# A change to a kernel

A Trainium2 kernel in raw Bass. Each change is traced through the code before it is run; then its result is given, and at the end why.

## The inputs

From the reference program:

~~~python
D_MODEL = 2048
BATCH = 1
SEQ = 256
DEPTH = 1
CHUNK = 64
Q_BLOCK = 128
N_MEM = 256
EPS = 1e-6
MLA_HEADS = 16
Q_LORA_RANK = 512
KV_LORA_RANK = 512
QK_NOPE_DIM = 128
QK_ROPE_DIM = 64
V_HEAD_DIM = 128
ROPE_BASE = 10000.0
MLA_WIDTH = MLA_HEADS * V_HEAD_DIM
MLSTM_HEADS = 8
MLSTM_QK_DIM = 128
MLSTM_V_DIM = 256
MLSTM_CONV = 4
MLSTM_QK_WIDTH = MLSTM_HEADS * MLSTM_QK_DIM
MLSTM_V_WIDTH = MLSTM_HEADS * MLSTM_V_DIM
CROSS_HEADS = 4
CROSS_HEAD_DIM = 128
CROSS_WIDTH = CROSS_HEADS * CROSS_HEAD_DIM
D_FF = 5632
FFN_CONV = 3
IN_SPLITS = (Q_LORA_RANK, KV_LORA_RANK, QK_ROPE_DIM,
             MLSTM_QK_WIDTH, MLSTM_QK_WIDTH, MLSTM_V_WIDTH, MLSTM_HEADS, MLSTM_HEADS, MLSTM_V_WIDTH,
             D_MODEL, D_MODEL)
IN_WIDTH = (Q_LORA_RANK + KV_LORA_RANK + QK_ROPE_DIM + 2 * MLSTM_QK_WIDTH + MLSTM_V_WIDTH
            + 2 * MLSTM_HEADS + MLSTM_V_WIDTH + 2 * D_MODEL)
kernel_name = "hybrid_mla_mlstm_gated_streaming_layer"
~~~

The reference program's inputs, by name, type and shape:

~~~text
x: float32 [1, 256, 2048]
mem: float32 [1, 256, 2048]
positions: int32 [1, 256]
g_mix: float32 [1, 2048]
w_in: float32 [1, 2048, 11344]
g_qa: float32 [1, 512]
w_qb: float32 [1, 512, 3072]
g_kva: float32 [1, 512]
w_kvb: float32 [1, 512, 4096]
g_qn_nope: float32 [1, 128]
g_qn_pe: float32 [1, 64]
g_kn_nope: float32 [1, 128]
g_kn_pe: float32 [1, 64]
conv_qk: float32 [1, 4, 2048]
b_if: float32 [1, 16]
g_hnorm: float32 [1, 8, 256]
p_a: float32 [1, 2048, 2048]
p_b: float32 [1, 2048, 2048]
w_out: float32 [1, 2048, 2048]
g_cross: float32 [1, 2048]
g_mem: float32 [1, 2048]
wq_c: float32 [1, 2048, 512]
wk_c: float32 [1, 2048, 512]
wv_c: float32 [1, 2048, 512]
g_cq: float32 [1, 128]
g_ck: float32 [1, 128]
wo_c: float32 [1, 512, 2048]
g_ffn: float32 [1, 2048]
w_up: float32 [1, 2048, 11264]
conv_ffn: float32 [1, 3, 11264]
b_conv_ffn: float32 [1, 11264]
w_down: float32 [1, 5632, 2048]
~~~

## The kernel

This version passes the check below. Parts that the changes do not touch are left out, as marked.

~~~python
import math
import numpy as np
from contextlib import ExitStack
import concourse.bass as bass
from concourse import mybir
F32 = mybir.dt.float32
F32R = mybir.dt.float32r
BF16 = mybir.dt.bfloat16
I32 = mybir.dt.int32
ALU = mybir.AluOpType
ACT = mybir.ActivationFunctionType
AX_X = mybir.AxisListType.X
P = 128
D = 2048
T = 256
TT = T // P
KC = D // P
HALF_ROOT = math.sqrt(0.5)
EPS = 1e-6
LORA = 512
LC = LORA // P
MLA_HEADS = 16
PAIRS = MLA_HEADS // 2
NOPE, ROPE = 128, 64
# ... lines 25 to 31 left out
FC = D_FF // P
CHUNK = 64
BLK = 512
NBLK = D // BLK
KPB = KC // 2
SLOTS = 4
N_NARROW = 2
G_QA = 0
G_NARROW = G_QA + KPB
G_KV = G_NARROW + N_NARROW
G_QK = G_KV + KPB
G_MLA = G_QK + KPB
MLA_PER = 2 + 2 + KPB
# ... lines 45 to 56 left out
DOWN_PER = 8
DOWN_ITER = FC * 2 // DOWN_PER
# ... lines 59 to 65 stand in the diff
    COLS[_name] = _at
    _at += _n
NCOLS = _at
class Pos:
    def __init__(self, base, j=0, per=0):
        self.base, self.j, self.per = base, j, per
    def n(self, c):
        return self.base + c if self.per == 0 else self.per * self.j + (self.base + c)
    def slot(self, c):
# ... lines 75 to 82 stand in the diff
            return ctx.enter_context(nc.sbuf_tensor(name, shape, dt))
        made = {}
        def sem(name):
            if name not in made:
                made[name] = ctx.enter_context(nc.semaphore(name))
            return made[name]
# ... lines 89 to 95 left out
            return res
        cols = sb("cols", [P, NCOLS])
# ... lines 98 to 104 stand in the diff
        a_tok = sb("a_tok", [P, TT, 8])
        e_tok = sb("e_tok", [P, TT, 8])
        w_raw = sb("w_raw", [P, SLOTS, 1024])
        w_hi = sb("w_hi", [P, SLOTS, 1024], F32R)
        w_lo = sb("w_lo", [P, SLOTS, 1024], F32R)
# ... lines 110 to 118 left out
        y_a, y_b, qa_t, kv_t, mem_t = rb["y_a"], rb["y_b"], rb["qa_t"], rb["kv_t"], rb["mem_t"]
        mem_tok, mem_n, ck, cv, cq, c_sq, c_p, c_pt, h_ff = (
            rb[n] for n in ("mem_tok", "mem_n", "ck", "cv", "cq", "c_sq", "c_p", "c_pt", "h_ff"))
        DV1 = ML_DV + 1
# ... lines 123 to 129 stand in the diff
             ("kpe", [P, 2, T], F32), ("ncm", [8, T], F32), ("cos_g", [P, TT, ROPE], F32),
             ("sin_g", [P, TT, ROPE], F32),
             ("gq", [P, 2, T], F32), ("gk", [P, 2, T], F32), ("gp", [P, T], F32),
             ("q_tok", [P, TT, 2, P], F32), ("k_tok", [P, TT, 2, P], F32),
             ("pe_n", [P, TT, 2, ROPE], F32), ("pe_tok", [P, TT, 2, ROPE], F32), ("pe_b", [P, TT, 2, ROPE], F32),
# ... lines 135 to 141 stand in the diff
             ("mg", [P, TT, BLK], F32)],
            [("x_pad", [P, 4096], F32), ("yc", [P, 4, 2, T], F32R), ("x_pad2", [P, 2048], F32),
             ("x_tok", [P, TT, D], F32), ("x_sq", [P, TT, BLK], F32)],
# ... lines 145 to 153 stand in the diff
                            "x_tok", "ua", "ub", "xa", "xb", "h_st", "r_diag", "r_bc"))
# ... lines 155 to 162 stand in the diff
            return a.rearrange("p t (h d) -> p t h d", h=2)
        ps = ctx.enter_context(nc.psum_tensor("ps", [P, 8, BLK], F32))
        GEMM, ATT = 0, 4
        STORES = [(half, t, n) for half in range(2) for t in range(TT) for n in range(2)]
        landed = [sem(f"landed{i}") for i in range(SLOTS)]
        hi_made, lo_made, w_used = sem("hi_made"), sem("lo_made"), sem("w_used")
        def col(name, i=0, rows=slice(0, P)):
            c = COLS[name] + i
            return cols[rows, c:c + 1]
# ... lines 172 to 180 left out
        def qk_bank(i):
            return GEMM + 2 * (i % 2)
# ... lines 183 to 202 stand in the diff
                sp.dma_start(w_raw[:, g % SLOTS, :], stream[g]).then_inc(landed[g % SLOTS], 16)
            for i, (half, t, n) in enumerate(STORES):
                c0 = (2 * half + n) * BLK
                sp.wait_ge(sem("out_made"), i + 1)
                sp.dma_start(out[t * P:(t + 1) * P, c0:c0 + BLK], x_tok[:, t, c0:c0 + BLK]
                             ).then_inc(sem("stored"), 16)
# ... lines 209 to 219 stand in the diff
            for t in range(TT):
                pool.dma_start(mem_tok[:, t, :], mem[t * P:(t + 1) * P, :]).then_inc(sem(f"mem_landed{t}"), 16)
            pool.wait_ge(sem("mg_lo"), 2 * NBLK)
            for t in range(TT):
# ... lines 224 to 233 stand in the diff
                        b_hi, b_lo = (w[:, s, k * BLK:(k + 1) * BLK] for w in (w_hi, w_lo))
                        o = ps[:, banks + t, :]
                        pe.matmul(o, a_hi, b_hi, start=(kc == 0), stop=False)
                        pe.matmul(o, a_hi, b_lo, start=False, stop=False)
                        mm = pe.matmul(o, a_lo, b_hi, start=False, stop=(kc == last_kc))
                mm.then_inc(w_used, 1)
# ... lines 240 to 275 left out
            def transposed_pair(n, src, i):
                if i >= 4:
                    pe.wait_ge(sem("norm_lo"), KC * n + 2 * (i - 3))
                for k in range(2):
                    for t in range(TT):
                        kc = 2 * i + k
                        mm = pe.transpose(ps[:, ATT + i % 4, k * T + t * P:k * T + (t + 1) * P],
                                          src[:, t, kc * P:(kc + 1) * P], ident)
                mm.then_inc(sem("norm_T"), 1)
            def normed(n):
# ... lines 286 to 310 stand in the diff
                for k in range(8):
# ... lines 312 to 317 stand in the diff
                    if i == 1 and b == 0:
                        pe.wait_ge(sem("lat_lo"), LC)
                    for k in range(2):
                        for t in range(TT):
                            kc = 2 * b + k
                            mm = pe.transpose(ps[:, ATT + 2 + b, k * T + t * P:k * T + (t + 1) * P],
                                              lat_tok[:, i, t, kc * P:(kc + 1) * P], ident)
# ... lines 325 to 330 stand in the diff
                    pe.wait_ge(sem("kpg_made"), 1)
                    pe.matmul(ps[0:ROPE, ATT + 1, T:2 * T], rot[0:ROPE, 0:ROPE], kpx[:, 1, :], start=True, stop=True,
                              skip_group_check=True).then_inc(sem("kp_rot"), 1)
                if c == 4:
                    latent_T(0)
            for c in range(KPB):
# ... lines 337 to 345 left out
                if c == 2:
                    pe.wait_ge(sem("rope_g"), 2)
                    for i in range(2):
                        for t in range(TT):
                            at = (2 * i + t) * ROPE
# ... lines 351 to 356 left out
            def mla_pass(pos, it, filler):
# ... lines 358 to 426 left out
                for h in range(2):
                    o = ps[:, A3, h * T:(h + 1) * T]
                    pe.matmul(o, v_pair[:, 0, h, :], prt[:, h, 0:T], start=(h == 0), stop=False,
                              skip_group_check=True)
# ... lines 431 to 438 left out
            def mlstm_pass(pos, j, bank):
# ... lines 440 to 442 left out
                for i in range(2):
                    q_all = qk[:, bass.ds(2 * j + i, 1), :]
                    q_late = qk[:, bass.ds(2 * j + i, 1), P:T]
                    pe.matmul(ps[:, ATT + i, 0:T], k_st[:, i, 0:P], q_all, start=True, stop=True,
                              skip_group_check=True)
                    mm = pe.matmul(ps[:, ATT + i, T:T + P], k_st[:, i, P:T], q_late, start=True, stop=True,
# ... lines 449 to 455 stand in the diff
                pe.wait_ge(sem("ml_p"), 2 * j + 2)
                for i in range(2):
                    v0, v1 = (v_aug[:, t, bass.ds(2 * j + i, 1), :] for t in range(TT))
# ... lines 459 to 541 left out
                pe.wait_ge(sem("norm_lo"), KC + max(KC - 4, 2 * (c + 1)))
# ... lines 543 to 606 left out
                        pe.wait_ge(sem("r_diag"), 2 * TT)
# ... lines 608 to 640 left out
        def _(act):
            def split(pos, c):
                if pos.per == 0 and pos.base + c + SLOTS >= G_END:
                    return
                s = pos.slot(c)
                act.wait_ge(landed[s], pos.landed(c + SLOTS))
                act.wait_ge(w_used, pos.n(c) + 1)
                act.activation(w_hi[:, s, :], w_raw[:, s, :], ACT.Copy).then_inc(hi_made, 1)
            def norm_begin(n, src, scratch, ready):
                for t in range(TT):
                    act.wait_ge(*ready[t])
                    act.activation(scratch[:, t, :], src[:, t, :], ACT.Square, accum_out=tiny[:, t:t + 1]
                                   ).then_inc(sem("norm_ss"), 1)
                norm_scale(n, src, scratch)
            def norm_scale(n, src, scratch):
# ... lines 656 to 666 stand in the diff
                                   scale=col(gain, kc)).then_inc(sem("norm_hi"), 1)
            def block_hi(pre, n, bank, gain):
                for b in range(2):
                    act.wait_ge(sem(pre + "_T"), 2 * n + b + 1)
                    for k in range(2):
                        kc = 4 * n + 2 * b + k
                        act.activation(u[:, kc, 0, :], ps[:, bank + b, k * T:(k + 1) * T], ACT.Copy,
                                       scale=col(gain, kc)).then_inc(sem(pre + "_hi"), 1)
            def block_squares(pre, n, at):
                cols_n = slice(n * BLK, (n + 1) * BLK)
                for t in range(TT):
# ... lines 678 to 682 left out
                    act.activation(x_sq[:, t, :], x_tok[:, t, cols_n], ACT.Square,
                                   accum_out=tiny[:, at + NBLK * t + n:at + NBLK * t + n + 1]
# ... lines 685 to 712 stand in the diff
                                   accum_out=tiny[:, 8 + 2 * i + t:9 + 2 * i + t]).then_inc(sem("lat_ss"), 1)
                act.wait_ge(sem("lat_mv"), i + 1)
                act.activation(tiny[:, 16 + 2 * i:18 + 2 * i], tiny[:, 12 + 2 * i:14 + 2 * i], ACT.Sqrt
# ... lines 716 to 718 left out
                for t in range(TT):
                    act.activation(lat_tok[:, i, t, :], ps[:, bank + t, :], ACT.Copy,
                                   scale=tiny[:, 20 + 2 * i + t:21 + 2 * i + t]).then_inc(sem("lat_n"), 1)
            def latent_hi(i, dst, gain):
                for b in range(2):
                    act.wait_ge(sem("lat_T"), 2 * i + b + 1)
                    for k in range(2):
                        kc = 2 * b + k
                        act.activation(dst[:, kc, 0, :], ps[:, ATT + 2 + b, k * T:(k + 1) * T], ACT.Copy,
                                       scale=col(gain, kc)).then_inc(sem("lat_hi"), 1)
# ... lines 729 to 737 stand in the diff
            act.activation(kpx[:, 2, :], gp[0:ROPE, :], ACT.Copy).then_inc(sem("kpx_made"), 1)
            act.activation(kpx[:, 0, :], gp[0:ROPE, :], ACT.Square).then_inc(sem("kpx_made"), 1)
            act.activation(zi8[:], gp[64:72, :], ACT.Copy).then_inc(sem("z8"), 1)
            act.activation(zf8[:], gp[96:104, :], ACT.Copy).then_inc(sem("z8"), 1)
            for c in range(KPB):
                split(pos, G_KV + c)
                if c == 0:
                    act.wait_ge(sem("f_made"), 1)
                    act.activation(g8a[:], zf8[:], ACT.Abs).then_inc(sem("ls_act"), 1)
                    act.wait_ge(sem("ls_act"), 1)
                    act.activation(g8b[:], g8a[:], ACT.Exp, scale=-1.0).then_inc(sem("ls_act"), 1)
# ... lines 749 to 761 left out
            for c in range(KPB):
# ... lines 763 to 767 left out
                if c == 3:
                    act.wait_ge(sem("rope_T"), 1)
                    for i, dst in enumerate((cos_g, sin_g)):
                        act.activation(dst[:], ps[:, ATT + 1, 2 * i * ROPE:2 * (i + 1) * ROPE].rearrange(
                            "p (t d) -> p t d", t=TT), ACT.Copy).then_inc(sem("tables"), 1)
                if c == 4:
                    latent_hi(1, kv_t, "g_kva")
            def conv_first(i):
                act.wait_ge(sem("z_made"), i + 1)
# ... lines 777 to 783 stand in the diff
                act.activation(prt[:], ps[:, ATT:ATT + 2, 0:384], ACT.Square).then_inc(sem("sqq_made"), 1)
                act.preload_act_table_set("natural_log_exp_and_others")
# ... lines 786 to 790 left out
                act.activation(y[:, :, 0:4], y[:, :, 0:4], ACT.Exp, scale=-0.5).then_inc(sem("rms_y"), 1)
                split(pos, 3)
                act.activation(pr[:, :, 0:T], ps[:, ATT + 2:ATT + 4, 0:T], ACT.Square).then_inc(sem("sqk_made"), 1)
                act.activation(v_pair[:], heads(ps[:, ATT + 2:ATT + 4, T:2 * T]), ACT.Copy).then_inc(sem("v_made"), 1)
# ... lines 795 to 797 left out
                act.activation(y[:, :, 4:6], y[:, :, 4:6], ACT.Exp, scale=-0.5).then_inc(sem("rms_y"), 1)
                split(pos, 4)
# ... lines 800 to 805 stand in the diff
                split(pos, 7)
                scores = (ATT + 3, ATT + 1)
                act.wait_ge(sem("neg_max"), it + 1)
                for h in range(2):
                    for t in range(TT):
                        n = 2 * h + t
                        act.activation(pr[:, h, t * P:t * P + (t + 1) * P],
                                       ps[:, scores[h], t * P:t * P + (t + 1) * P], ACT.Exp,
                                       bias=tiny[:, 28 + n:29 + n], scale=MLA_SCALE,
                                       accum_out=tiny[:, 32 + n:33 + n]).then_inc(sem("p_exp"), 1)
# ... lines 816 to 818 left out
                act.activation(prt[:, 1, :], ps[:, ATT + 2, 0:384], ACT.Copy).then_inc(sem("pt_1"), 1)
# ... lines 820 to 825 left out
                if filler == "v":
                    for t in range(TT):
                        act.activation(v_aug[:, t, bass.ds(2 * (it - 3), 2), 0:ML_DV],
                                       ps[:, GEMM + t, :].rearrange("p (h d) -> p h d", h=2), ACT.Copy,
                                       scale=r_x0[:, t:t + 1])
                act.wait_ge(sem("attended"), it + 1)
# ... lines 832 to 843 stand in the diff
                    act.activation(sig[:, t, :], ps[:, bank + t, :], ACT.Sigmoid, scale=r_x0[:, t:t + 1]).then_inc(sem("sig_made"), 1)
            act.wait_ge(sem("attended"), PAIRS)
# ... lines 846 to 852 left out
            def mlstm_pass(pos, j, bank):
# ... lines 854 to 877 left out
                for i in range(2):
                    act.wait_ge(sem("yb_T"), 2 * j + (i + 1))
                    for half in range(2):
                        n = 2 * i + half
                        act.activation(y_b[:, bass.ds(4 * j + n, 1), 0, :],
                                       ps[:, ATT + 2 + i, half * T:(half + 1) * T], ACT.Copy,
                                       scale=dcol("g_hnorm", 4 * j + n)).then_inc(sem("yb_hi"), 1)
# ... lines 885 to 1062 left out
        def _(dve):
            TTo, TS, STT = dve.tensor_tensor, dve.tensor_scalar, dve.scalar_tensor_tensor
            steps = 0
            def step(ins):
                nonlocal steps
                steps += 1
                ins.then_inc(sem("dve_step"), 1)
                dve.wait_ge(sem("dve_step"), steps)
            def split(pos, c):
                if pos.per == 0 and pos.base + c + SLOTS >= G_END:
                    return
                s = pos.slot(c)
# ... lines 1075 to 1081 stand in the diff
                dve.wait_ge(sem("norm_r"), n + 1)
                TS(scratch[:, 0, :], src[:, 0, :], tiny[:, 6:7], None, ALU.mult).then_inc(sem("norm_xn0"), 1)
            def norm_pair(n, dst, gain, i):
                dve.wait_ge(sem("norm_hi"), KC * n + 2 * i + 2)
                for k in range(2):
                    kc = 2 * i + k
                    STT(dst[:, kc, 1, :], ps[:, ATT + i % 4, k * T:(k + 1) * T], col(gain, kc),
                        dst[:, kc, 0, :].bitcast(F32), ALU.mult, ALU.subtract).then_inc(sem("norm_lo"), 1)
            def block_lo(pre, n, bank, gain):
                for b in range(2):
                    dve.wait_ge(sem(pre + "_hi"), 4 * n + 2 * b + 2)
                    for k in range(2):
                        kc = 4 * n + 2 * b + k
                        STT(u[:, kc, 1, :], ps[:, bank + b, k * T:(k + 1) * T], col(gain, kc),
# ... lines 1096 to 1147 stand in the diff
                    ).then_inc(sem("lat_mv"), 1)
                dve.wait_ge(sem("lat_rt"), i + 1)
                dve.reciprocal(tiny[:, 20 + 2 * i:22 + 2 * i], tiny[:, 16 + 2 * i:18 + 2 * i]
                               ).then_inc(sem("lat_r"), 1)
            def latent_lo(i, dst, gain):
                for b in range(2):
                    dve.wait_ge(sem("lat_hi"), 4 * i + 2 * b + 2)
                    for k in range(2):
# ... lines 1156 to 1166 stand in the diff
            dve.wait_ge(sem("kpx_made"), 2)
            TS(kpx[:, 1, :], kpx[:, 2, :], col("g_kn_pe", 0, slice(0, ROPE)), None, ALU.mult
               ).then_inc(sem("kpg_made"), 1)
            dve.wait_ge(sem("z8"), 2)
            TS(zf8[:], zf8[:], col("b_f", 0, slice(0, 8)), None, ALU.add).then_inc(sem("f_made"), 1)
            TS(zi8[:], zi8[:], col("b_i", 0, slice(0, 8)), None, ALU.add)
            for c in range(KPB):
                split(pos, G_KV + c)
                if c == 0:
                    dve.wait_ge(sem("ls_act"), 2)
                    TS(g8b[:], g8b[:], 1.0, None, ALU.add).then_inc(sem("e_plus"), 1)
# ... lines 1178 to 1229 left out
            def mla_pass(pos, it, taps=None):
# ... lines 1231 to 1292 left out
                for h in range(2):
                    for t in range(TT):
                        k = 2 * h + t
                        ins = TS(pr[:, h, t * P:t * P + (t + 1) * P], pr[:, h, t * P:t * P + (t + 1) * P],
# ... lines 1297 to 1314 left out
                TTo(y_a[:, pair_rows(it), 1, :], ps[:, ATT + 3, :].rearrange("p (h t) -> p h t", h=2),
                    y_a[:, pair_rows(it), 0, :].bitcast(F32), ALU.subtract).then_inc(sem("ya_lo"), 1)
# ... lines 1317 to 1324 left out
            dve.wait_ge(sem("attended"), PAIRS)
            def stage_m(j):
# ... lines 1327 to 1333 stand in the diff
                dve.wait_ge(sem("ml_scored"), j + 1)
                for i in range(2):
                    TS(w_ml[:, i, 0:T], ps[:, ATT + 2, i * T:(i + 1) * T],
                       a_tok[:, 0, bass.ds(2 * j + i, 1)], 0.0, ALU.add, ALU.min).then_inc(sem("ml_arg"), 1)
                    TS(w_ml[:, i, T:T + P], ps[:, ATT + 2, i * T + P:(i + 1) * T],
                       a_tok[:, 1, bass.ds(2 * j + i, 1)], 0.0, ALU.add, ALU.min).then_inc(sem("ml_arg"), 1)
                split(pos, 1)
                for i in range(2):
                    dve.wait_ge(sem("ml_w"), 2 * j + (i + 1))
                    for d in (0, T):
                        TTo(w_ml[:, i, d:d + P], w_ml[:, i, d:d + P], tri, ALU.mult).then_inc(sem("ml_tri"), 1)
# ... lines 1345 to 1368 left out
                for i in range(2):
                    for t in range(TT):
                        k = 2 * i + t
                        STT(hn[:, i, t, :], hn[:, i, t, :], tiny[:, 52 + k:53 + k],
                            sig[:, t, i * ML_DV:(i + 1) * ML_DV], ALU.mult, ALU.mult).then_inc(sem("yb_tok"), 1)
# ... lines 1374 to 1378 left out
                for i in range(2):
                    dve.wait_ge(sem("yb_hi"), 4 * j + 2 * (i + 1))
                    for half in range(2):
                        k = 2 * i + half
                        STT(y_b[:, bass.ds(4 * j + k, 1), 1, :].rearrange("p o t -> p (o t)"),
# ... lines 1384 to 1389 stand in the diff
            def merge_pass(pos, it, last):
                for c in range(KPB):
                    split(pos, c)
                dve.wait_ge(sem("sig_made"), TT * (NBLK + 1) + TT * it)
                for t in range(TT):
                    TTo(mg_a[:, t, :], ps[:, GEMM + t, :], sig[:, t, :], ALU.mult).then_inc(sem("mga"), 1)
# ... lines 1396 to 1398 left out
                for t in range(TT):
                    TTo(mg[:, t, :], ps[:, ATT + t, :], sgb[:, t, :], ALU.mult).then_inc(sem("mgb_read"), 1)
# ... lines 1401 to 1523 left out
                       ).then_inc(sem("r_diag"), 1)
# ... lines 1525 to 1608 left out
def lay_out(i):
    f = np.float32
    w_in = np.asarray(i["w_in"])[0]
    at = np.cumsum([0, 512, 512, 64, 1024, 1024, 2048, 8, 8, 2048, 2048, 2048])
# ... lines 1613 to 1661 left out
    stream = np.concatenate(chunks)
    assert stream.shape[0] == G_END
# ... lines 1664 to 1670 stand in the diff
        put(name, np.asarray(i[name])[0].reshape(LC, P).T, LC)
    for name in ("g_qn_nope", "g_kn_nope", "g_cq", "g_ck"):
# ... lines 1673 to 1678 left out
    put("inv_freq", np.tile(inv.astype(f), 4))
# ... lines 1680 to 1687 left out
    mats = np.zeros((P, 5 * P), f)
# ... lines 1689 to 1694 left out
    mats[:, 2 * P:3 * P] = 1.0 / P
    for h in range(2):
# ... lines 1697 to 1703 stand in the diff
    import concourse.bacc as bacc
    from concourse.bass_utils import run_bass_kernel_spmd
# ... lines 1706 to 1715 left out
~~~

## The check

Each version is built for the chip and then run in the instruction-level simulator with its race detector on. The run must end, and the outputs must be finite and agree with the reference within bounds. A version can fail by a data race, a semaphore race, a deadlock, NaN or inf, wrong values, a read of memory that it has not written, or a refusal by the build. The simulator fills memory that was never written with NaN and refuses most reads of bytes that still belong to an earlier tile.

## Change 1, to the kernel above

~~~diff
--- before.py
+++ after.py
@@ -59,7 +59,7 @@
 G_END = G_DOWN + FC * 2
 COLS = {}
 _at = 0
-for _name, _n in (("g_mix", KC), ("g_mem", KC), ("g_cross", KC), ("g_ffn", KC), ("g_qa", LC), ("g_kva", LC),
+for _name, _n in (("g_mem", KC), ("g_cross", KC), ("g_ffn", KC), ("g_qa", LC), ("g_kva", LC),
                   ("g_hnorm", KC), ("g_qn_nope", 1), ("g_kn_nope", 1), ("g_qn_pe", 1), ("g_kn_pe", 1),
                   ("g_qn_swap", 1), ("g_cq", 1), ("g_ck", 1), ("inv_freq", 1), ("b_i", 1), ("b_f", 1),
                   ("conv_qk", 64), ("conv_ffn", 2 * FC * 4), ("eps", 1)):
@@ -75,8 +75,9 @@
         return (self.base + c) % SLOTS
     def landed(self, c):
         uses = (self.base + c) // SLOTS + 1
-        return 16 * uses if self.per == 0 else (16 * self.per // SLOTS) * self.j + 16 * uses
-def build(nc, x, mem, positions, cols_d, mats_d, stream, out):
+        halves = 16 if (self.base + c) % SLOTS == 0 else 32
+        return 16 * uses + halves if self.per == 0 else (16 * self.per // SLOTS) * self.j + (16 * uses + halves)
+def build(nc, x, x_t, mem, positions, cols_d, mats_d, stream, out):
     ctx = ExitStack()
     with ctx:
         def sb(name, shape, dt=F32):
@@ -98,7 +99,7 @@
         mats = sb("mats", [P, 5 * P])
         ident, rot = mats[:, 0:P], mats[:, P:2 * P]
         mean_nope, mean_pe, tri = mats[:, 2 * P:3 * P], mats[:, 3 * P:4 * P], mats[:, 4 * P:5 * P]
-        ones8 = sb("ones8", [8, P])
+        ones = sb("ones", [P, P])
         q_early = sb("q_early", [P, P], BF16)
         k_late = sb("k_late", [P, P], BF16)
         tiny = sb("tiny", [P, 64])
@@ -123,7 +124,7 @@
         zv_b = TT * ML_HEADS * DV1 * 4
         zz = region(
             "zz", 16448 + 16384 + 24 * 1024,
-            [("x0_sq", [P, TT, D], F32), ("x0_pad", [P, 16], F32), ("x0_tok", [P, TT, D], F32)],
+            [("x0_t", [P, KC + KC * T], F32)],
             [("zv_pad", [P, zv_b // 4], F32), ("lat_tok", [P, 2, TT, LORA], F32), ("kpx", [ROPE, 3, T], F32),
              ("zi8", [8, T], F32), ("zf8", [8, T], F32), ("g8a", [8, T], F32), ("g8b", [8, T], F32)],
             [("v_aug", [P, TT, ML_HEADS, DV1], F32), ("qk", [P, 16, T], F32),
@@ -135,7 +136,7 @@
              ("v_pair", [P, TT, 2, P], F32), ("pr", [P, 2, 384], F32), ("prt", [P, 2, 384], F32),
              ("r0_bc", [P, 1, T], F32)],
             [("mpad", [P, zv_b // 4 + 16 * T + 5 * T], F32),
-             ("sig", [P, TT, BLK], F32), ("k_st", [P, 2, T], F32), ("m_st", [8, 2, T], F32),
+             ("sig", [P, TT, BLK], F32), ("k_st", [P, 2, T], F32), ("m_st", [P, 2, T], F32),
              ("w_ml", [P, 2, 384], F32), ("hn", [P, 2, TT, T], F32), ("junk", [P, T], F32)],
             [("mg_t", [P, KC, 2, T], F32R), ("mg_pad", [P, (zv_b + 16384 + 5120 - 32768) // 4], F32),
              ("mg_sig", [P, TT, BLK], F32), ("sgb", [P, TT, BLK], F32), ("mg_a", [P, TT, BLK], F32),
@@ -145,9 +146,9 @@
             [("ua", [P, 4, T], F32), ("ub", [P, 4, T], F32), ("xa", [P, 4, T], F32), ("xb", [P, 4, T], F32)],
             [("dpad", [P, 4096], F32), ("h_st", [P, 4, 2, T], F32R), ("r_diag", [P, TT, P], F32),
              ("r_bc", [P, 1, T], F32)])
-        (x0_sq, x0_tok, lat_tok, kpx, zi8, zf8, g8a, g8b, v_aug, qk, kpe, ncm, cos_g, sin_g, gq, gk, gp, q_tok,
+        (x0_t, lat_tok, kpx, zi8, zf8, g8a, g8b, v_aug, qk, kpe, ncm, cos_g, sin_g, gq, gk, gp, q_tok,
          k_tok, pe_n, pe_tok, pe_b, v_pair, pr, prt, r0_bc, sig, k_st, m_st, w_ml, hn, junk, mg_t, sgb, mg_a, mg, x_sq, yc, x_tok, ua, ub, xa, xb, h_st, r_diag, r_bc) = (
-            zz[n] for n in ("x0_sq", "x0_tok", "lat_tok", "kpx", "zi8", "zf8", "g8a", "g8b", "v_aug", "qk", "kpe",
+            zz[n] for n in ("x0_t", "lat_tok", "kpx", "zi8", "zf8", "g8a", "g8b", "v_aug", "qk", "kpe",
                             "ncm", "cos_g", "sin_g", "gq", "gk", "gp", "q_tok", "k_tok", "pe_n", "pe_tok", "pe_b",
                             "v_pair", "pr", "prt", "r0_bc",
                             "sig", "k_st", "m_st", "w_ml", "hn", "junk", "mg_t", "sgb", "mg_a", "mg", "x_sq", "yc",
@@ -155,8 +156,13 @@
         cos_t, sin_t = (q_tok[:, t, :, :].rearrange("p h d -> p (h d)") for t in range(TT))
         m_rms, y_rms, r_rms = tiny[:, 0:12], tiny[:, 12:24], tiny[:, 40:52]
         r0_diag = k_tok
+        x0_pairs = pr[:].rearrange("p h t -> p (h t)")
+        x0_pair, x0_sum = x0_pairs[:, 0:2 * T], x0_pairs[:, 2 * T:3 * T]
         z_qk = v_aug[:].rearrange("p t h d -> p (t h d)")[:, 12 * DV1:12 * DV1 + 4 * T].rearrange("p (m t) -> p m t", m=4)
         r_x0, eps_x0 = tiny[:, 62:64], tiny[:, 24:26]
+        XT_LANDED = [16, 32, 32, 32]
+        def x0_part(kc):
+            return x0_t[:, KC + kc * T:KC + (kc + 1) * T], x0_t[:, kc:kc + 1]
         def by_token(a):
             return a.rearrange("p (t g) -> p t g", t=TT)
         def heads(a):
@@ -183,20 +189,23 @@
         block = ctx.enter_context(nc.Block())
         @block.sync
         def _(sp):
-            sp.dma_start(ident, mats_d[:, 0:P]).then_inc(sem("ident_landed"), 16)
-            for half in range(2):
-                for t in range(TT):
-                    cs = slice(half * D // 2, (half + 1) * D // 2)
-                    sp.dma_start(x0_tok[:, t, cs], x[t * P:(t + 1) * P, cs]).then_inc(sem(f"x_landed{half}"), 16)
-                for g in (2 * half, 2 * half + 1):
-                    sp.dma_start(w_raw[:, g, :], stream[g]).then_inc(landed[g], 16)
-            turns = G_END // SLOTS - 1
+            def x_piece(i):
+                cs = slice(KC + 2 * i * T if i else 0, KC + 2 * (i + 1) * T)
+                return sp.dma_start(x0_t[:, cs], x_t[:, cs])
+            for g in range(SLOTS):
+                x_piece(g).then_inc(landed[g] if g else sem("xt_landed"), 16)
+                sp.dma_start(w_raw[:, g, :], stream[g]).then_inc(landed[g], 16)
+            for g in range(SLOTS):
+                sp.wait_ge(lo_made, g + 1)
+                x_piece(SLOTS + g).then_inc(landed[g], 16)
+                sp.dma_start(w_raw[:, g, :], stream[SLOTS + g]).then_inc(landed[g], 16)
+            turns = G_END // SLOTS - 2
             with sp.Fori(0, turns) as j:
                 for g in range(SLOTS):
-                    sp.wait_ge(lo_made, SLOTS * j + (g + 1))
+                    sp.wait_ge(lo_made, SLOTS * j + (SLOTS + g + 1))
                     sp.wait_ge(landed[g], 16)
                     sp.dma_start(w_raw[:, g, :],
-                                 stream[bass.ds(SLOTS * j + (SLOTS + g), 1)].rearrange("o p n -> p (o n)")
+                                 stream[bass.ds(SLOTS * j + (2 * SLOTS + g), 1)].rearrange("o p n -> p (o n)")
                                  ).then_inc(landed[g], 16)
             for g in range(G_END - G_END % SLOTS, G_END):
                 sp.wait_ge(lo_made, g - SLOTS + 1)
@@ -209,11 +218,39 @@
             sp.wait_ge(sem("stored"), 16 * NBLK * TT)
         @block.gpsimd
         def _(pool):
-            pool.dma_start(cols[:, 0:KC], cols_d[:, 0:KC]).then_inc(sem("g_mix_landed"), 16)
-            pool.wait_ge(sem("x_landed0"), 32)
-            pool.dma_start(cols[:, KC:], cols_d[:, KC:]).then_inc(sem("cols_landed"), 16)
-            pool.dma_start(mats[:, P:], mats_d[:, P:]).then_inc(sem("mats_landed"), 16)
-            pool.dma_start(gq[:, 0, :].bitcast(I32), positions.partition_broadcast(P)).then_inc(sem("pos_landed"), 16)
+            pool.wait_ge(landed[3], 32)
+            pool.dma_start(mats[:], mats_d).then_inc(sem("consts_landed"), 16)
+            pool.dma_start(cols[:], cols_d).then_inc(sem("consts_landed"), 16)
+            pool.dma_start(gq[:, 0, :].bitcast(I32), positions.partition_broadcast(P)).then_inc(sem("consts_landed"), 16)
+            angle, term = prt[:, 0, 0:T], prt[:, 1, 0:T]
+            done = 0
+            def ang(ins):
+                nonlocal done
+                done += 1
+                ins.then_inc(sem("angles"), 1)
+                pool.wait_ge(sem("angles"), done)
+            pool.wait_ge(sem("consts_landed"), 48)
+            TWO_PI = 2 * np.pi
+            c1 = 6.28125
+            c2 = float(np.floor((TWO_PI - c1) * 2 ** 20) / 2 ** 20)
+            c3 = float(TWO_PI - c1 - c2)
+            BIG = 1.5 * 2.0 ** 23
+            PI_IN = 3.1415925
+            ang(pool.tensor_copy(gq[:, 1, :], gq[:, 0, :].bitcast(I32)))
+            ang(pool.tensor_scalar(gq[:, 1, :], gq[:, 1, :], col("inv_freq"), None, ALU.mult))
+            ang(pool.tensor_scalar(angle, gq[:, 1, :], float(1.0 / TWO_PI), BIG, ALU.mult, ALU.add))
+            ang(pool.tensor_scalar(angle, angle, BIG, None, ALU.subtract))
+            ang(pool.tensor_scalar(term, angle, -c1, None, ALU.mult))
+            ang(pool.tensor_tensor(gk[:, 0, :], term, gq[:, 1, :], ALU.add))
+            ang(pool.tensor_scalar(term, angle, -c2, None, ALU.mult))
+            ang(pool.tensor_tensor(gk[:, 0, :], term, gk[:, 0, :], ALU.add))
+            ang(pool.tensor_scalar(term, angle, -c3, None, ALU.mult))
+            ang(pool.tensor_tensor(gk[:, 0, :], term, gk[:, 0, :], ALU.add))
+            ang(pool.tensor_scalar(angle, gk[:, 0, :], float(np.pi / 2), -TWO_PI, ALU.is_gt, ALU.mult))
+            ang(pool.tensor_scalar(term, gk[:, 0, :], float(np.pi / 2), None, ALU.add))
+            ang(pool.tensor_tensor(gk[:, 1, :], term, angle, ALU.add))
+            ang(pool.tensor_scalar(gk[:, 1, :], gk[:, 1, :], -PI_IN, PI_IN, ALU.max, ALU.min))
+            pool.tensor_scalar(gk[:, 0, :], gk[:, 0, :], -PI_IN, PI_IN, ALU.max, ALU.min).then_inc(sem("angles"), 1)
             pool.wait_ge(sem("kpe_made"), 3)
             pool.dma_start(kpe[ROPE:2 * ROPE, 1, :], kpe[0:ROPE, 0, :]).then_inc(sem("kpe_copied"), 16)
             pool.wait_ge(w_used, G_WOUT)
@@ -224,10 +261,11 @@
                 pool.dma_start(x_tok[:, t, :], x[t * P:(t + 1) * P, :]).then_inc(sem(f"x_again{t}"), 16)
         @block.tensor
         def _(pe):
-            def by_tokens(pos, c, act, kc0, last_kc, banks):
+            def by_tokens(pos, c, act, kc0, last_kc, banks, half_ready=False):
                 s = pos.slot(c)
-                pe.wait_ge(lo_made, pos.n(c) + 1)
                 for k in range(2):
+                    if k or not half_ready:
+                        pe.wait_ge(lo_made, pos.n(c) + 1)
                     kc = kc0 + k
                     for t in range(TT):
                         a_hi, a_lo = (act[:, kc, half, t * P:(t + 1) * P] for half in (0, 1))
@@ -286,25 +324,20 @@
                 pe.wait_ge(sem("norm_xn0"), n)
                 pe.wait_ge(sem("norm_xn1"), n)
             pos = Pos(0)
-            pe.wait_ge(sem("ident_landed"), 16)
-            pe.wait_ge(sem("x_landed0"), 32)
-            for i in range(4):
-                transposed_pair(0, x0_tok, i)
+            pe.wait_ge(sem("x0_steps"), 1)
+            for i in range(16):
+                zero = y_a[:, 0, :, :].rearrange("p h t -> p (h t)")
+                pe.matmul(ps[:, ATT + 3, :], zero[:, 0:P], zero, start=True, stop=True)
             for c in range(KPB):
                 pe.wait_ge(sem("norm_lo"), 2 * (c + 1))
-                by_tokens(pos, G_QA + c, u, 2 * c, KC - 1, GEMM)
                 if c == 0:
-                    pe.wait_ge(sem("x_landed1"), 32)
-                if c < 4:
-                    transposed_pair(0, x0_tok, 4 + c)
+                    pe.wait_ge(sem("x0_steps"), 2)
+                by_tokens(pos, G_QA + c, u, 2 * c, KC - 1, GEMM, half_ready=(c == 0))
             def spread(diag, bank):
                 for t in range(TT):
                     mm = pe.matmul(ps[:, bank, t * P:(t + 1) * P], mean_nope, diag[:, t, :], start=True, stop=True,
                                    skip_group_check=True)
                 mm.then_inc(sem("r_spread"), 1)
-            pe.wait_ge(sem("mats_landed"), 16)
-            pe.wait_ge(sem("r_diag"), TT)
-            spread(r0_diag[:, :, 0, :], ATT + 1)
             for c in range(N_NARROW):
                 sl = pos.slot(G_NARROW + c)
                 pe.wait_ge(lo_made, G_NARROW + c + 1)
@@ -312,6 +345,11 @@
                     kc = 8 * c + k
                     mm = feature_tile(ps[:, ATT, 0:T], sl, k * P, (k + 1) * P, u, kc, kc == 0, kc == KC - 1)
                 mm.then_inc(w_used, 1)
+            pe.wait_ge(sem("x0_steps"), 3)
+            for t in range(TT):
+                mm = pe.matmul(ps[:, ATT + 1, t:t + 1], x0_sum[:, t * P:(t + 1) * P], ones[:, 0:1], start=True,
+                               stop=True, skip_group_check=True)
+            mm.then_inc(sem("norm_ms"), 1)
             def latent_T(i):
                 pe.wait_ge(sem("lat_n"), TT * (i + 1))
                 for b in range(2):
@@ -325,6 +363,10 @@
                     mm.then_inc(sem("lat_T"), 1)
             for c in range(KPB):
                 by_tokens(pos, G_KV + c, u, 2 * c, KC - 1, GEMM + 2)
+                if c == 0:
+                    pe.wait_ge(sem("consts_landed"), 48)
+                    pe.wait_ge(sem("r_diag"), TT)
+                    spread(r0_diag[:, :, 0, :], ATT + 1)
                 if c == 2:
                     pe.wait_ge(sem("kpx_made"), 2)
                     pe.matmul(ps[0:ROPE, ATT + 1, 0:T], mean_pe[0:ROPE, 0:ROPE], kpx[:, 0, :], start=True, stop=True)
@@ -449,7 +491,7 @@
                                    skip_group_check=True)
                 if j:
                     pe.wait_ge(sem("yb_lo"), 4 * j - 2)
-                mm = pe.matmul(ps[:, ATT + 2, :], ones8[:], m_st[:].rearrange("p h t -> p (h t)"), start=True,
+                mm = pe.matmul(ps[:, ATT + 2, :], ones[:], m_st[:].rearrange("p h t -> p (h t)"), start=True,
                                stop=True).then_inc(sem("ml_scored"), 1)
                 for c in (1, 2, 3):
                     by_tokens(pos, c, u, 2 * c, KC - 1, bank)
@@ -656,11 +698,11 @@
                 act.wait_ge(sem("norm_mv"), n + 1)
                 act.activation(tiny[:, 4:6], tiny[:, 2:4], ACT.Sqrt).then_inc(sem("norm_rt"), 1)
                 act.wait_ge(sem("norm_r"), n + 1)
-                act.wait_ge(sem("norm_ss"), TT * min(n + 1, 3))
+                act.wait_ge(sem("norm_ss"), 4 + TT)
                 act.activation(scratch[:, 1, :], src[:, 1, :], ACT.Copy, scale=tiny[:, 7:8]
                                ).then_inc(sem("norm_xn1"), 1)
             def norm_pair(n, dst, gain, i):
-                act.wait_ge(sem("norm_T"), KC // 2 * n + i + 1)
+                act.wait_ge(sem("norm_T"), i + 1)
                 for k in range(2):
                     kc = 2 * i + k
                     act.activation(dst[:, kc, 0, :], ps[:, ATT + i % 4, k * T:(k + 1) * T], ACT.Copy,
@@ -685,28 +727,38 @@
                                    ).then_inc(sem(pre + "_ss"), 1)
             def wout_bank(n):
                 return GEMM + 2 * (1 - n % 2)
-            def first_split(g):
-                act.wait_ge(landed[g], 16)
-                act.activation(w_hi[:, g, :], w_raw[:, g, :], ACT.Copy).then_inc(hi_made, 1)
-            def x0_squares(t):
-                act.wait_ge(sem("x_landed0"), 32)
-                act.wait_ge(sem("x_landed1"), 32)
-                act.activation(x0_sq[:, t, :], x0_tok[:, t, :], ACT.Square, accum_out=tiny[:, t:t + 1]
-                               ).then_inc(sem("norm_ss"), 1)
+            def x0_high(i):
+                for k in range(2):
+                    kc = 2 * i + k
+                    a, g = x0_part(kc)
+                    act.activation(u[:, kc, 0, :], a, ACT.Copy, scale=g).then_inc(sem("norm_hi"), 1)
             pos = Pos(0)
-            act.wait_ge(sem("g_mix_landed"), 16)
+            act.preload_act_table_set("natural_log_exp_and_others")
             for g in range(SLOTS):
-                norm_pair(0, u, "g_mix", g)
-                first_split(g)
+                if g == 0:
+                    act.wait_ge(sem("xt_landed"), 16)
+                else:
+                    act.wait_ge(landed[g], 32)
+                x0_high(g)
+                if g == 0:
+                    act.wait_ge(landed[0], 16)
+                    act.activation(w_hi[:, 0, 0:BLK], w_raw[:, 0, 0:BLK], ACT.Copy).then_inc(sem("half_hi"), 1)
+                    act.activation(w_hi[:, 0, BLK:], w_raw[:, 0, BLK:], ACT.Copy).then_inc(hi_made, 1)
+                else:
+                    act.activation(w_hi[:, g, :], w_raw[:, g, :], ACT.Copy).then_inc(hi_made, 1)
             for c in range(KPB):
                 if c < 4:
-                    norm_pair(0, u, "g_mix", 4 + c)
+                    act.wait_ge(landed[c], 48 if c == 0 else 64)
+                    x0_high(4 + c)
                 split(pos, G_QA + c)
-                if c in (1, 2):
-                    x0_squares(c - 1)
-                if c == 4:
-                    act.wait_ge(sem("norm_mv"), 1)
-                    act.activation(tiny[:, 4:6], tiny[:, 2:4], ACT.Sqrt).then_inc(sem("norm_rt"), 1)
+                if 2 <= c < 6:
+                    act.wait_ge(sem("norm_lo"), 4 * (c - 1))
+                    part = x0_t[:, KC + 4 * (c - 2) * T:KC + 4 * (c - 1) * T]
+                    act.activation(part, part, ACT.Square).then_inc(sem("norm_ss"), 1)
+            for c in range(N_NARROW):
+                split(pos, G_NARROW + c)
+            act.wait_ge(sem("norm_mv"), 1)
+            act.activation(tiny[:, 4:6], tiny[:, 2:4], ACT.Sqrt).then_inc(sem("norm_rt"), 1)
             def latent(i, bank):
                 for t in range(TT):
                     act.activation(lat_tok[:, i, t, :], ps[:, bank + t, :], ACT.Square,
@@ -729,9 +781,7 @@
             latent(0, GEMM)
             act.wait_ge(sem("r_spread"), 1)
             act.activation(r0_bc[:, 0, :], ps[:, ATT + 1, 0:T], ACT.Copy).then_inc(sem("r_bc"), 1)
-            for c in range(N_NARROW):
-                split(pos, G_NARROW + c)
-            act.wait_ge(sem("angles"), 1)
+            act.wait_ge(sem("angles"), 15)
             act.activation(sin_t, gk[:, 0, :], ACT.Sin).then_inc(sem("tables"), 1)
             act.activation(cos_t, gk[:, 1, :], ACT.Sin).then_inc(sem("tables"), 1)
             act.wait_ge(sem("narrow"), 1)
@@ -777,7 +827,6 @@
                 for m in range(4):
                     act.activation(qk[:, 4 * i + m, :], z_qk[:, m, :], ACT.Copy,
                                    scale=col("conv_qk", 16 * i + (4 * m + 3))).then_inc(sem("cv_first"), 1)
-            conv_first(0)
             def mla_pass(pos, it, filler):
                 split(pos, 0)
                 split(pos, 1)
@@ -800,6 +849,8 @@
                 act.wait_ge(sem("mla_T"), 3 * it + 1)
                 act.activation(gq[:].rearrange("p h t -> p (h t)"), ps[:, ATT, :], ACT.Copy).then_inc(sem("gq_made"), 1)
                 split(pos, 5)
+                if isinstance(it, int) and it < 4:
+                    conv_first(it)
                 split(pos, 6)
                 act.wait_ge(sem("mla_T"), 3 * it + 2)
                 act.activation(gp[:], ps[:, ATT + 1, 0:T], ACT.Copy).then_inc(sem("gq_made"), 1)
@@ -832,12 +883,10 @@
                 act.activation(y_a[:, pair_rows(it), 0, :],
                                ps[:, ATT + 3, :].rearrange("p (h t) -> p h t", h=2), ACT.Copy
                                ).then_inc(sem("ya_hi"), 1)
-                if filler == "qk":
-                    conv_first(it + 1)
-            for j in range(3):
-                mla_pass(Pos(G_MLA + j * MLA_PER), j, "qk")
-            with act.Fori(0, 4) as j:
-                mla_pass(Pos(G_MLA + 3 * MLA_PER, j, MLA_PER), j + 3, "v")
+            for j in range(4):
+                mla_pass(Pos(G_MLA + j * MLA_PER), j, "qk" if j < 3 else "v")
+            with act.Fori(0, 3) as j:
+                mla_pass(Pos(G_MLA + 4 * MLA_PER, j, MLA_PER), j + 4, "v")
             mla_pass(Pos(G_MLA + 7 * MLA_PER), 7, "zo")
             def sigmoid_block(bank):
                 for t in range(TT):
@@ -1075,7 +1124,7 @@
                 dve.wait_ge(hi_made, pos.n(c) + SLOTS + 1)
                 TTo(w_lo[:, s, :], w_raw[:, s, :], w_hi[:, s, :].bitcast(F32), ALU.subtract).then_inc(lo_made, 1)
             def norm_begin(n, src, scratch):
-                dve.wait_ge(sem("norm_ss"), TT * (n + 1))
+                dve.wait_ge(sem("norm_ss"), 4 + TT)
                 TS(tiny[:, 2:4], tiny[:, 0:2], 1.0 / D, EPS, ALU.mult, ALU.add).then_inc(sem("norm_mv"), 1)
                 dve.wait_ge(sem("norm_rt"), n + 1)
                 dve.reciprocal(tiny[:, 6:8], tiny[:, 4:6]).then_inc(sem("norm_r"), 1)
@@ -1096,52 +1145,64 @@
                             u[:, kc, 0, :].bitcast(F32), ALU.mult, ALU.subtract).then_inc(sem(pre + "_lo"), 1)
             def wout_bank(n):
                 return GEMM + 2 * (1 - n % 2)
-            dve.memset(ones8[:], 1.0)
+            dve.memset(y_a[:, 0, :, :].bitcast(F32), 0.0).then_inc(sem("x0_steps"), 1)
+            dve.memset(ones[:], 1.0)
             step(dve.memset(q_early[:], 0.0))
             step(dve.memset(k_late[:], 0.0))
             dve.memset(q_early[0:1, 0:CHUNK], 1.0)
             dve.memset(k_late[0:1, CHUNK:2 * CHUNK], -1e30)
             pos = Pos(0)
+            def x0_low(i):
+                dve.wait_ge(sem("norm_hi"), 2 * i + 2)
+                for k in range(2):
+                    kc = 2 * i + k
+                    a, g = x0_part(kc)
+                    STT(u[:, kc, 1, :], a, g, u[:, kc, 0, :].bitcast(F32), ALU.mult, ALU.subtract
+                        ).then_inc(sem("norm_lo"), 1)
             for g in range(SLOTS):
-                norm_pair(0, u, "g_mix", g)
+                x0_low(g)
+                if g == 0:
+                    dve.wait_ge(sem("half_hi"), 1)
+                    TTo(w_lo[:, 0, 0:BLK], w_raw[:, 0, 0:BLK], w_hi[:, 0, 0:BLK].bitcast(F32), ALU.subtract
+                        ).then_inc(sem("x0_steps"), 1)
+                    dve.wait_ge(hi_made, 1)
+                    TTo(w_lo[:, 0, BLK:], w_raw[:, 0, BLK:], w_hi[:, 0, BLK:].bitcast(F32), ALU.subtract
+                        ).then_inc(lo_made, 1)
+                    continue
                 dve.wait_ge(hi_made, g + 1)
                 TTo(w_lo[:, g, :], w_raw[:, g, :], w_hi[:, g, :].bitcast(F32), ALU.subtract).then_inc(lo_made, 1)
-            for c in range(6):
+            for c in range(KPB):
                 if c < 4:
-                    norm_pair(0, u, "g_mix", 4 + c)
+                    x0_low(4 + c)
                 split(pos, G_QA + c)
-                if c == 3:
-                    dve.wait_ge(sem("norm_ss"), TT)
-                    TS(tiny[:, 2:4], tiny[:, 0:2], 1.0 / D, EPS, ALU.mult, ALU.add).then_inc(sem("norm_mv"), 1)
-                    dve.wait_ge(sem("norm_mv"), 1)
-                    step(TS(eps_x0, tiny[:, 2:4], EPS, None, ALU.mult))
-                if c == 4:
-                    dve.wait_ge(sem("norm_rt"), 1)
-                    dve.reciprocal(r_x0, tiny[:, 4:6]).then_inc(sem("norm_r"), 1)
-                    dve.wait_ge(sem("norm_r"), 1)
-                    for t in range(TT):
-                        dve.wait_ge(sem("ident_landed"), 16)
-                        TS(r0_diag[:, t, 0, :], ident, r_x0[:, t:t + 1], float(P), ALU.mult, ALU.mult
-                           ).then_inc(sem("r_diag"), 1)
-            TWO_PI = 2 * np.pi
-            c1 = 6.28125
-            c2 = float(np.floor((TWO_PI - c1) * 2 ** 20) / 2 ** 20)
-            c3 = float(TWO_PI - c1 - c2)
-            BIG = 1.5 * 2.0 ** 23
-            PI_IN = 3.1415925
-            dve.wait_ge(sem("pos_landed"), 16)
-            dve.wait_ge(sem("cols_landed"), 16)
-            step(dve.tensor_copy(gq[:, 1, :], gq[:, 0, :].bitcast(I32)))
-            step(TS(gq[:, 1, :], gq[:, 1, :], col("inv_freq"), None, ALU.mult))
-            step(TS(gp[:], gq[:, 1, :], float(1.0 / TWO_PI), BIG, ALU.mult, ALU.add))
-            step(TS(gp[:], gp[:], BIG, None, ALU.subtract))
-            step(STT(gk[:, 0, :], gp[:], -c1, gq[:, 1, :], ALU.mult, ALU.add))
-            step(STT(gk[:, 0, :], gp[:], -c2, gk[:, 0, :], ALU.mult, ALU.add))
-            step(STT(gk[:, 0, :], gp[:], -c3, gk[:, 0, :], ALU.mult, ALU.add))
-            step(TS(gp[:], gk[:, 0, :], float(np.pi / 2), -TWO_PI, ALU.is_gt, ALU.mult))
-            step(STT(gk[:, 1, :], gk[:, 0, :], float(np.pi / 2), gp[:], ALU.add, ALU.add))
-            step(TS(gk[:, 1, :], gk[:, 1, :], -PI_IN, PI_IN, ALU.max, ALU.min))
-            TS(gk[:, 0, :], gk[:, 0, :], -PI_IN, PI_IN, ALU.max, ALU.min).then_inc(sem("angles"), 1)
+                if 3 <= c < 7:
+                    g = c - 3
+                    dve.wait_ge(sem("norm_ss"), g + 1)
+                    at = KC + 4 * g * T
+                    two = x0_t[:, at:at + 2 * T], x0_t[:, at + 2 * T:at + 4 * T]
+                    if g == 0:
+                        step(TTo(x0_pair, two[0], two[1], ALU.add))
+                    else:
+                        for part in two:
+                            step(TTo(x0_pair, x0_pair, part, ALU.add))
+            TTo(x0_sum, x0_pair[:, 0:T], x0_pair[:, T:2 * T], ALU.add).then_inc(sem("x0_steps"), 1)
+            def x0_stats():
+                dve.wait_ge(sem("norm_ms"), 1)
+                TS(tiny[:, 2:4], ps[:, ATT + 1, 0:TT], 1.0 / D, EPS, ALU.mult, ALU.add).then_inc(sem("norm_mv"), 1)
+                dve.wait_ge(sem("norm_mv"), 1)
+                step(TS(eps_x0, tiny[:, 2:4], EPS, None, ALU.mult))
+            def x0_root():
+                dve.wait_ge(sem("norm_rt"), 1)
+                dve.reciprocal(r_x0, tiny[:, 4:6]).then_inc(sem("norm_r"), 1)
+                dve.wait_ge(sem("norm_r"), 1)
+                dve.wait_ge(sem("consts_landed"), 48)
+                for t in range(TT):
+                    TS(r0_diag[:, t, 0, :], ident, r_x0[:, t:t + 1], float(P), ALU.mult, ALU.mult
+                       ).then_inc(sem("r_diag"), 1)
+            split(pos, G_NARROW)
+            x0_stats()
+            x0_root()
+            split(pos, G_NARROW + 1)
             def latent(i):
                 dve.wait_ge(sem("lat_ss"), TT * (i + 1))
                 STT(tiny[:, 12 + 2 * i:14 + 2 * i], tiny[:, 8 + 2 * i:10 + 2 * i], 1.0 / LORA, eps_x0, ALU.mult, ALU.add
@@ -1156,11 +1217,7 @@
                         kc = 2 * b + k
                         STT(dst[:, kc, 1, :], ps[:, ATT + 2 + b, k * T:(k + 1) * T], col(gain, kc),
                             dst[:, kc, 0, :].bitcast(F32), ALU.mult, ALU.subtract).then_inc(sem("lat_lo"), 1)
-            for c in (6, 7):
-                split(pos, G_QA + c)
             latent(0)
-            for c in range(N_NARROW):
-                split(pos, G_NARROW + c)
             dve.wait_ge(w_used, G_NARROW + N_NARROW)
             dve.wait_ge(sem("r_bc"), 1)
             TTo(gp[:], ps[:, ATT, 0:T], r0_bc[:, 0, :], ALU.mult).then_inc(sem("narrow"), 1)
@@ -1327,7 +1384,7 @@
                 if j:
                     dve.wait_ge(sem("ml_scored"), j)
                 for i in range(2):
-                    TS(m_st[:, i, :], ncm[:], mats[0:8, 2 * j + i:2 * j + i + 1], None, ALU.mult
+                    TS(m_st[0:8, i, :], ncm[:], mats[0:8, 2 * j + i:2 * j + i + 1], None, ALU.mult
                        ).then_inc(sem("m_staged"), 1)
             def mlstm_pass(pos, j):
                 split(pos, 0)
@@ -1384,6 +1441,7 @@
                             ps[:, ATT + 2 + i, half * T:(half + 1) * T], dcol("g_hnorm", 4 * j + k),
                             y_b[:, bass.ds(4 * j + k, 1), 0, :].bitcast(F32).rearrange("p o t -> p (o t)"),
                             ALU.mult, ALU.subtract).then_inc(sem("yb_lo"), 1)
+            step(dve.memset(m_st[:], 0.0))
             stage_m(0)
             for j in range(NBLK):
                 mlstm_pass(Pos(G_ML + j * KPB), j)
@@ -1664,7 +1722,9 @@
     cols = np.zeros((P, NCOLS), f)
     def put(name, v, n=1):
         cols[:v.shape[0], COLS[name]:COLS[name] + n] = v.reshape(v.shape[0], n)
-    for name in ("g_mix", "g_mem", "g_cross", "g_ffn"):
+    g_mix = np.asarray(i["g_mix"])[0].reshape(KC, P).T
+    x_t = np.concatenate([g_mix, np.asarray(i["x"])[0].reshape(T, KC, P).transpose(2, 1, 0).reshape(P, KC * T)], 1)
+    for name in ("g_mem", "g_cross", "g_ffn"):
         put(name, np.asarray(i[name])[0].reshape(KC, P).T, KC)
     put("g_hnorm", np.asarray(i["g_hnorm"])[0].reshape(KC, P).T, KC)
     for name in ("g_qa", "g_kva"):
@@ -1697,7 +1757,7 @@
         mats[h * ROPE:(h + 1) * ROPE, 3 * P + h * ROPE:3 * P + (h + 1) * ROPE] = 1.0 / ROPE
     mats[:, 4 * P:5 * P] = np.triu(np.ones((P, P), f))
     return {
-        "x": np.asarray(i["x"])[0], "mem": np.asarray(i["mem"])[0], "positions": np.asarray(i["positions"])[0],
+        "x": np.asarray(i["x"])[0], "x_t": x_t, "mem": np.asarray(i["mem"])[0], "positions": np.asarray(i["positions"])[0],
         "cols": cols, "mats": mats, "stream": stream,
     }
 def kernel(**inputs):
~~~

### Trace

1. Hunks in diff order.
- `COLS` loses `g_mix`.
- `Pos.landed` gains `halves`; `build` gains `x_t`.
- `ones8` [8,P] becomes `ones` [P,P].
- Region `zz` holds `x0_t` in place of `x0_sq`/`x0_tok`; `m_st` grows to 128 partitions.
- `x0_pair` and `x0_sum` alias `pr`.
- SP: x pieces share `landed[g]`, and `turns` drops by one.
- Pool: one `consts_landed`, plus 15 `angles` ops on `gq`, `gk`, `prt`.
- PE: warm-up matmuls into `ATT+3`, `half_ready`, no x transposes, `norm_ms` matmuls in `ATT+1`, and `spread` moved.
- ACT: `x0_high`, in-place squares, new `norm_ss`/`norm_T` counts, narrow splits moved, `conv_first` moved, pass 3 unrolled.
- DVE: `x0_low`, sums, stats, angles removed, `m_st` zeroed.
- `lay_out` makes `x_t`.

2. Do the `landed` counts agree? Slot 0 gets `stream[0]` only (16), since piece 0 goes to `xt_landed`. After `lo_made` 1 it gets piece 4 and `stream[4]`, making 48. Slots 1 to 3 reach 32, then 64. For `split(pos, 0)`, `landed(4)` has uses 2, so 32+16 = 48. For slot 1 it is 32+32 = 64. Next turn, c=4: uses 3, 48+16 = 64, which is 48 plus one DMA. The looped form adds the same constant. Each of ACT's prologue waits asks for the full sum of what has been issued on its semaphore; the Trainium skill (DMA page, why a DMA increments by 16) warns that of two DMAs in flight on one semaphore the later one can fill the count of the first. ACT's `landed[0]` at 16 cannot be met by piece 4, because SP issues that piece only after `lo_made` 1, which lies behind ACT's wait. Agrees.

3. Could SP's looped `sp.wait_ge(landed[g], 16)` be met by either of two DMAs on slots 1 to 3? It follows `lo_made` 4j+5+g. For g=1, j=0 that is 6, made by `split(pos, 1)` behind `landed` 64. All four increments are already in, so the wait selects nothing. Last trip: j = G_END//4 − 3, g=3 gives index 4(G_END//4) − 1, and the unchanged tail follows. Closed.

4. Piece ranges: piece 0 is columns 0 to 528, piece i is 16+512i to 528+512i, and piece 7 ends at 4112, the width of `x0_t`. `x_t` is [P,16] beside [P,16·256] from `transpose(2, 1, 0)`, matching `x0_part`. `x0_t` takes 16448 bytes. `lat_tok` starts at zv_b = 2·8·257·4 = 16448, so they do not overlap. `gq`, `pr`, `prt` and `k_tok` lie above 32832.

5. The split first chunk: ACT makes the `w_hi` half (`half_hi`), and DVE makes the `w_lo` half (`x0_steps` 2). PE waits `norm_lo` 2 and `x0_steps` 2, then uses columns 0:BLK for k=0. For k=1 it waits `lo_made` 1. `x0_steps` is raised only by DVE, as memset, half, sum. SP refills the slot after `lo_made` 1, itself behind `hi_made` 1. Sound.

6. Does the in-place square destroy x too soon? At ACT c=2 the wait is `norm_lo` 4, and the part is kc 0 to 3. At c=5 the wait is 16, for kc 12 to 15. ACT's own earlier reads precede `norm_hi`, hence `norm_lo`. Each part's pieces landed before `x0_high` ran on them. DVE reaches `x0_low(7)` at c=3, before it waits `norm_ss` 1, which ACT raised at c=2 on `norm_lo` 4. No cycle.

7. Sums: g=0 adds kc 0,1 to kc 2,3; later g add both pairs, each through `step`. `x0_sum` folds the halves and raises `x0_steps` to 3. Is it ordered after the last `x0_pair` write? That write was stepped. PE contracts 128 partitions against `ones[:, 0:1]`, giving [128,1] for each t. `ones` was memset on DVE ahead of later stepped ops. The second `start=True` clears bits, not data, and nothing accumulates there.

8. The narrow section, traced for a cycle. DVE has given `lo_made` 12 and `x0_steps` 3. PE runs narrow 9 and 10, then `norm_ms`. ACT's two narrow splits need `w_used` 9 and 10. DVE's `split(pos, G_NARROW)` needs `hi_made` 13, then stats raise `norm_mv`. ACT does the root, DVE the reciprocal and `r_diag`, then `hi_made` 14, already issued. PE finishes KV c=0 on `lo_made` 11 and spreads. ACT's `latent(0, GEMM)` is covered by `w_used` ≥ 8. DVE's latent and then `r_bc` follow. Everything advances.

9. PSUM: DVE reads `ATT+1` while PE writes `GEMM+2` or `GEMM+3`. PE's spread into `ATT+1` waits for `r_diag`, after that read. The kpx matmul into `ATT+1` waits for `kpx_made` 2, after ACT's `r0_bc` copy. Warm-ups hit `ATT+3`, unread until a later overwrite. No bank is shared by two engines here.

10. Warm-up operand: `y_a[:, 0, :, :]` is 2·256 = 512 columns, all zeroed by DVE before `x0_steps` 1. It is written through `bitcast(F32)` and multiplied as the tile's own dtype. Whether the builder objects to that is something the Trainium skill does not say; it stays a residual risk.

11. Pool: `consts_landed` 48 covers all three DMAs. The `ang` calls number 14 and the final clamp makes 15; ACT waits 15. Every op waits for its predecessor, which also meets the GPSIMD page's warning that consecutive Pool instructions are no barrier. All operands are SBUF. Separate multiply and add match the fused form for c1 and c2: they have short mantissas, so moderate integer products are exact. Position landing precedes its read. `prt` is next written by ACT, after `angles` 15.

12. Readers of `cols` and `mats`: DVE waits 48 before `ident` and PE before `spread`. ACT's first `col` use comes after `angles` 15. The early gains come from `x0_t`, landed with `xt_landed`, and DVE inherits that through `norm_hi`.

13. Norm 1 counts: `norm_ss` is 4+2 = 6, `norm_T` now starts at 0, and `norm_hi`/`norm_lo` still carry 16 from x. `norm_mv`, `norm_rt` and `norm_r` carry 1. Would a second token-major norm break `norm_T` at i+1? The later norms printed use `block_*` semaphores, and PE's `KC + max(...)` names n=1 only. Consistent.

14. `m_st` starts at 37952+4096+2048 = 44096, the bytes of `k_tok`, now on 128 partitions. The DVE memset follows `attended` PAIRS, after PE's last transposes of `k_tok`, and is stepped before `stage_m(0)`. Rows 8 to 127 stay zero, so the 128-row matmul gives the old sum.

15. `conv_first(it)` now sits in pass `it`, after `gq_made`. Chunks 0 to 3 are each done once. Unrolled passes 0 to 3 plus three looped ones at `G_MLA + 4 * MLA_PER`, `j + 4`, plus pass 7 make eight. Does DVE wait for `cv_first` before feeding `mla_T` 3it+1? Those DVE lines are left out. A cycle would need that order, and nothing printed shows it. Its overwrite of `z_qk` is also in left-out lines.

16. Weighing: no printed line yields a fault. The riskiest new access is the in-place square of `x0_t`, closed by `act.wait_ge(sem("norm_lo"), 4 * (c - 1))`. What remains is the unseen tap order (deadlock) and the warm-up operand (a refusal). The forecast is a pass.

Verdict before the run: it passes the check (chance of passing: 75 in 100).

### Result

The version passed the check. It also gave the right result on a Trainium2 chip.

## Why change 1 passed

A near version failed with a semaphore race:

~~~text
SemaphoreRace: Activation (I-5560) waits for semaphore $100 landed0 >= 16, which can be met by SP (I-53) (incremented it to 16) and also by SP (I-60) (incremented it to 32): on hardware the wait may pass after either.
~~~

From that version to this one:

~~~diff
--- before.py
+++ after.py
@@ -197,6 +197,6 @@
                 sp.dma_start(w_raw[:, g, :], stream[g]).then_inc(landed[g], 16)
             for g in range(SLOTS):
+                sp.wait_ge(lo_made, g + 1)
                 x_piece(SLOTS + g).then_inc(landed[g], 16)
-                sp.wait_ge(lo_made, g + 1)
                 sp.dma_start(w_raw[:, g, :], stream[SLOTS + g]).then_inc(landed[g], 16)
             turns = G_END // SLOTS - 2
~~~

Slot 0's first turn is the fragile place. `x_piece(g).then_inc(landed[g] if g else sem("xt_landed"), 16)` sends piece 0 elsewhere, so `landed[0]` gets only `stream[0]`, 16, before ACT's `act.wait_ge(landed[0], 16)`. Piece 4 also raises `landed[0]`. In this version `sp.wait_ge(lo_made, g + 1)` stands before it. `lo_made` 1 comes from DVE after `hi_made` 1, which ACT raises only after its wait on 16. When ACT waits, one DMA alone can meet the value.

The near version issued piece 4 before that wait. Its message names the result: Activation's `landed0 >= 16` can be met by SP I-53 (to 16) and by I-60 (to 32). The message gives no operands, but in SP's program order the first two increments of `landed[0]` are `stream[0]` and piece 4, and piece 4 is the seventh instruction after `stream[0]`, as I-60 is after I-53. The rule on ambiguous increments is the checker's message. The Trainium skill's DMA page gives the hardware ground: up to 16 engines post separately, and two DMAs in flight on one semaphore can fill 16 before the first has landed. ACT could then read unlanded parts of `w_raw` slot 0; not run on a chip.

ACT's next waits ask for everything issued on their semaphore: 32 on slots 1 to 3, then 48 on slot 0 and 64 on the others. SP's looped wait on 16 asks for less, but it follows a `lo_made` count that already implies those sums.

The trace in hindsight. The forecast was right. Step 2 decided it: piece 4 goes out "only after `lo_made` 1, which lies behind ACT's wait", the very order the near version lacked. Step 3 closed the loop's 16 wait as well: 64 is already in for slots 1 to 3. The counts recheck: 48 and 64, 14 plus 1 `angles`, `m_st` at 44096. Step 16 ranked the in-place square as riskiest, but the near run points to the shared `landed[0]`. The pass settles step 10's doubt about the warm-up operand, and step 15's about the `cv_first` order, which rested on left-out lines.

To carry over. When a second DMA stream is put on a semaphore that already counts another, check for each wait that its value is the full sum of the DMAs it counts and that no later DMA on it can be issued before those have landed, unless an earlier wait already guarantees it.
